# A change to a kernel

A Trainium2 kernel in Tile. Each change is traced through the code before it is run; then its result is given, and at the end why.

## The inputs

From the reference program:

~~~python
D_MODEL = 1024
BATCH = 1
SEQ = 2048
DEPTH = 2
DEC_BATCH = 1
DEC_SEQ = 32
PAST_LEN = 1024
CHUNK = 64
HEAD_DIM = 64
H_A = 8
KV_A = 2
WINDOW_A = 128
N_PREV_A = WINDOW_A // CHUNK
H_B = 8
N_PREV_B = 8
BAND_B = N_PREV_B * CHUNK
MAX_REL = 128
ROPE_THETA = 10000.0
D_LRU = D_MODEL
N_BLOCKS = 16
BLOCK = D_LRU // N_BLOCKS
CONV_W = 4
C_GATE = 8.0
N_AB = (DEPTH + 1) // 2
N_LRU = DEPTH // 2
EPS = 1e-6
PROJ_SIZES = (H_A * HEAD_DIM, KV_A * HEAD_DIM, KV_A * HEAD_DIM, H_A * HEAD_DIM,
              H_B * HEAD_DIM, H_B * HEAD_DIM, H_B * HEAD_DIM, H_B * HEAD_DIM)
IN_AB = sum(PROJ_SIZES)
MIX_AB = (H_A + H_B) * HEAD_DIM
kernel_name = 'hybrid_stream_swa_band_rglru_step'
_drawn_inputs = setup_inputs
def setup_inputs(seed: int = 0) -> dict:
    key = jax.random.key(seed)
    ks = jax.random.split(key, 24)
    wa_rows = min(WINDOW_A, PAST_LEN)
    wb_rows = min(BAND_B, PAST_LEN)
    f32 = jnp.float32
    nrm = lambda k, shape, sc: jax.random.normal(k, shape, f32) * sc
    ac = jax.random.uniform(ks[22], (N_LRU, D_LRU), f32, minval=0.9, maxval=0.999)
    a_base = ac ** (1.0 / C_GATE)
    return {
        'x_prompt': nrm(ks[0], (BATCH, SEQ, D_MODEL), 1.0),
        'x_sample': nrm(ks[1], (DEC_BATCH, DEC_SEQ, D_MODEL), 1.0),
        'cache_a_k': nrm(ks[2], (N_AB, DEC_BATCH, wa_rows, KV_A, HEAD_DIM), 1.0),
        'cache_a_v': nrm(ks[3], (N_AB, DEC_BATCH, wa_rows, KV_A, HEAD_DIM), 1.0),
        'cache_b_k': nrm(ks[4], (N_AB, DEC_BATCH, wb_rows, H_B, HEAD_DIM), 1.0),
        'cache_b_v': nrm(ks[5], (N_AB, DEC_BATCH, wb_rows, H_B, HEAD_DIM), 1.0),
        'state_c_h': nrm(ks[6], (N_LRU, DEC_BATCH, D_LRU), 0.5),
        'state_c_conv': nrm(ks[7], (N_LRU, DEC_BATCH, CONV_W - 1, D_LRU), 1.0),
        'ln_pre': 1.0 + nrm(ks[8], (DEPTH, D_MODEL), 0.05),
        'ln_post': 1.0 + nrm(ks[9], (DEPTH, D_MODEL), 0.05),
        'w_in_ab': nrm(ks[10], (N_AB, D_MODEL, IN_AB), D_MODEL ** -0.5),
        'sinks_a': nrm(ks[11], (N_AB, H_A), 0.5),
        'relpos_b': nrm(ks[12], (N_AB, H_B, 2 * MAX_REL + 1), 0.1),
        'w_out_ab': nrm(ks[13], (N_AB, MIX_AB, D_MODEL), MIX_AB ** -0.5),
        'w_in_c': nrm(ks[14], (N_LRU, D_MODEL, 2 * D_LRU), D_MODEL ** -0.5),
        'conv_c_w': nrm(ks[15], (N_LRU, CONV_W, D_LRU), CONV_W ** -0.5),
        'conv_c_b': nrm(ks[16], (N_LRU, D_LRU), 0.01),
        'gate_c_wa': nrm(ks[17], (N_LRU, N_BLOCKS, BLOCK, BLOCK), BLOCK ** -0.5),
        'gate_c_ba': nrm(ks[18], (N_LRU, D_LRU), 0.01),
        'gate_c_wx': nrm(ks[19], (N_LRU, N_BLOCKS, BLOCK, BLOCK), BLOCK ** -0.5),
        'gate_c_bx': nrm(ks[20], (N_LRU, D_LRU), 0.01),
        'lambda_c': jnp.log(a_base) - jnp.log1p(-a_base),
        'w_out_c': nrm(ks[21], (N_LRU, D_LRU, D_MODEL), D_LRU ** -0.5),
    }
def setup_inputs(seed=0):
    import zlib
    import numpy as np
    out = dict(_drawn_inputs(seed))
    spreads = {}
    factors = {'sinks_a': 8.0, 'gate_c_ba': 23.096, 'gate_c_bx': 8.0}
    for name, (base, spread) in spreads.items():
        noise = np.random.default_rng([zlib.crc32(name.encode()), seed]).standard_normal(out[name].shape)
        drawn = base * np.exp(spread * noise) if base else spread * noise
        out[name] = __import__('jax').numpy.asarray(drawn.astype(out[name].dtype))
    for name, factor in factors.items():
        out[name] = (out[name] * factor).astype(out[name].dtype)
    return out
~~~

## The kernel

This version passes the check below. Parts that the changes do not touch are left out, as marked.

~~~python
from contextlib import ExitStack
import numpy as np
import concourse.bass as bass
import concourse.tile as tile
from concourse import mybir
from concourse._compat import with_exitstack
F32 = mybir.dt.float32
F32R = mybir.dt.float32r
AF = mybir.ActivationFunctionType
OP = mybir.AluOpType
AX = mybir.AxisListType
D = 1024
KT = 8
SEQ = 2048
PAD = 4
DEC = 32
S0 = SEQ + PAD
TOK = S0 + DEC
BLK = 352
T0 = [0, 352, 704, 1056, 1408, 1760]
BW = [352, 352, 352, 352, 352, 324]
NEG = -1.0e30
EPS = 1e-6
BIG = 3.0e38
N0 = 26
NVEC = 14
NWT = 3
CHK = 4
LOOK = {"A": 0.6, "V": 0.6, "G": 0.6, "SP": 1.5, "PE": 0.0}
EPSR = 0.1
PRE = 110.0
PF, PW, PA, PAS, PT = 0, 3, 2, 1, 1.5
VPEN, SPM = 0.0, 0.0
PK, PV = 2, 2
def f32(ap):
    return ap.bitcast(F32)
def _cols(ap):
    n = 1
    for x in ap.shape[1:]:
        n *= x
    return n
class Eng:
    def __init__(self, sch, name, eng):
        self.sch, self.name, self.eng = sch, name, eng
    def __getattr__(self, op):
        fn = getattr(self.eng, op)
        def call(*a, **k):
            k2 = dict(k)
            outs = [k2[x] for x in ("out", "accum_out") if hasattr(k2.get(x), "tensor")]
            aps = [x for x in a if hasattr(x, "tensor")]
            if "out" not in k2:
                outs.append(aps[0])
                aps = aps[1:]
            ins = aps + [v for x, v in k2.items() if x not in ("out", "accum_out") and hasattr(v, "tensor")]
            r = fn(*a, **k)
            self.sch.book(self.name, op, outs, ins, a, k)
            return r
# ... lines 58 to 60 left out
    def __init__(self, eng, ins=(), rings=(), cost=None, func=None):
        self.eng = eng if isinstance(eng, tuple) else (eng,)
        self.ins, self.rings, self.cost, self.func = ins, rings, cost, func
        self.since = None
class Ring:
    def __init__(self, sch, pool, shape, dtype, tag, bufs, halves=False):
        self.sch, self.tag = sch, tag
        ts = [pool.tile(shape, dtype, tag=f"{tag}_{i}", name=f"{tag}_{i}", bufs=1) for i in range(bufs)]
        if halves:
            sch.halves.update(t.tensor.name for t in ts)
            ts = [t[x:x + 64] for t in ts for x in (0, 64)]
        self.idle = [(0.0, i, t) for i, t in enumerate(ts)]
    def when(self, k=0):
        return sorted(x[0] for x in self.idle)[k] if k < len(self.idle) else None
    def get(self):
        x = min(self.idle, key=lambda z: z[:2])
        self.idle.remove(x)
        return x[2]
    def release(self, t):
        n = self.sch.kid(t)
        assert all(self.sch.kid(x[2]) != n for x in self.idle)
        self.idle.append((max(self.sch.w.get(n, 0.0), self.sch.r.get(n, 0.0)), self.sch.n, t))
class Sched:
    def __init__(self):
        self.t = {"PE": 0.0, "A": 0.0, "V": 0.0, "G": 0.0, "SP": 0.0, "DMA": 0.0}
        self.w, self.r, self.key = {}, {}, {}
        self.procs = []
        self.now = 0.0
        self.n = 0
        self.tab = None
        self.halves = set()
    def kid(self, ap):
        n = ap.tensor.name
        return (n, ap.start_partition()) if n in self.halves else n
# ... lines 95 to 147 left out
    def set(self, key, t=None):
        self.key[key] = self.now if t is None else t
    def spawn(self, gen, prio):
        self.n += 1
        p = [prio, self.n, gen, None]
        p[3] = next(gen, None)
        if p[3] is not None:
            self.procs.append(p)
            self.procs.sort(key=lambda q: (q[0], q[1]))
# ... lines 157 to 176 left out
    def pick(self, req):
# ... lines 178 to 182 left out
        best = None
        for i, e in enumerate(req.eng):
            if e == "PE":
                if t <= self.now + EPSR / 2:
# ... lines 187 to 199 left out
    def resume(self, p, e):
        req = p[3]
        tiles = [g.get() for g in req.rings]
        try:
            p[3] = p[2].send((e, tiles) if len(req.eng) > 1 else tiles)
        except StopIteration:
            self.procs.remove(p)
# ... lines 207 to 231 left out
                    if p[3].since is not None:
                        t = max(t, p[3].since + 1.0)
                    nxt = t if nxt is None else min(nxt, t)
                if nxt is None:
                    if until():
                        return
                    raise RuntimeError("stuck: " + "; ".join(
                        f"{p[0]} {p[2].__name__} {p[3].eng} {[x if isinstance(x, tuple) else '' for x in p[3].ins]} "
                        f"{[g.tag for g in p[3].rings if g.when() is None]} line {p[2].gi_frame.f_lineno}" for p in self.procs))
                self.now = max(self.now + 0.01, nxt)
@with_exitstack
def hybrid_kernel(ctx, tc, I, O):
    nc = tc.nc
    sch = Sched()
    V, A, G, PE, SP = [Eng(sch, n, e) for n, e in (("V", nc.vector), ("A", nc.scalar), ("G", nc.gpsimd),
                                                  ("PE", nc.tensor), ("SP", nc.sync))]
    ENG = {"V": V, "A": A, "G": G}
    R, spawn = Req, sch.spawn
    ctx.enter_context(tc.manual_schedule())
    const = ctx.enter_context(tc.tile_pool(name="const", bufs=1))
    dram = ctx.enter_context(tc.tile_pool(name="dram", bufs=1, space=bass.MemoryType.DRAM))
    wp = ctx.enter_context(tc.tile_pool(name="wp", bufs=1))
    hp = ctx.enter_context(tc.tile_pool(name="hp", bufs=1))
    xp = ctx.enter_context(tc.tile_pool(name="xp", bufs=1))
    pacc = ctx.enter_context(tc.tile_pool(name="pacc", bufs=1, space=bass.MemoryType.PSUM))
    pmisc = ctx.enter_context(tc.tile_pool(name="pmisc", bufs=1, space=bass.MemoryType.PSUM))
    def ring(pool, shape, tag, bufs, dtype=F32):
        return Ring(sch, pool, shape, dtype, tag, bufs)
    def dt(name, shape):
        return dram.tile(shape, F32, name=name, tag=name)
    kA, qA = dt("kA", [2, 128, TOK]), dt("qA", [2, 512, TOK])
    kB, qB = dt("kB", [2, 512, TOK]), dt("qB", [2, 512, TOK])
    kAs, kBs = dt("kAs", [2, 128, 160]), dt("kBs", [2, 512, 544])
    vA = dt("vA", [TOK, 2, 128])
    vB = [dt(f"vB{p}", [TOK, 2, 128]) for p in range(4)]
    vAs, vBs = dt("vAs", [160, 2, 128]), dt("vBs", [544, 8, 128])
    oT, zT, x2T = dt("oT", [D, TOK]), dt("zT", [D, TOK]), dt("x2T", [D, TOK])
    WSEQ = []
    for b in range(3):
        WSEQ += [I["w0"][i] for i in range(N0)]
    for b in range(3):
        WSEQ += [I["wo0"][i] for i in range(8)]
    for b in range(3):
        WSEQ += [I["w1"][i] for i in range(16)]
        WSEQ += [I["wo1"][i] for i in range(8)]
    WSEQ += [I["wo1"][i] for i in range(8)]
    wstr = ring(wp, [128, KT, 128], "wst", 2)
    whr, wlr = ring(wp, [128, KT, 128], "wh", NWT, F32R), ring(wp, [128, KT, 128], "wl", NWT, F32R)
    wst, wt = {}, {}
    def w_load():
        for i, src in list(enumerate(WSEQ))[2:]:
            t, = yield R("SP", rings=[wstr])
            SP.dma_start(out=t.rearrange("p k c -> p (k c)"), in_=src)
            wst[i] = t
            sch.set(("wst", i))
    def w_split():
        for i in range(2, len(WSEQ)):
            e, (h, l) = yield R(("A", "V"), [("wst", i), lambda: sch.w.get(wst[i].tensor.name)], [whr, wlr], cost=(0.95, 0.6))
            s = wst.pop(i)
            if e == "A":
                A.copy(h, s)
            else:
                V.tensor_copy(h, s)
            e, _ = yield R(("V", "G"), [h], cost=(1.14, 2.3))
            ENG[e].tensor_tensor(l, s, f32(h), OP.subtract)
            wstr.release(s)
            wt[i] = (h, l)
            sch.set(("W", i), sch.w[l.tensor.name])
    def w_done(i):
        h, l = wt.pop(i)
        whr.release(h)
        wlr.release(l)
    def ct(name, shape, d=F32):
        return const.tile(shape, d, name=name, tag=name)
    vec = ct("vec", [128, NVEC, 8])
    ident = ct("ident", [128, 128])
    ones = ct("ones", [128, 128])
    V.memset(ones, 1.0)
    epsT = ct("epsT", [128, 1])
    V.memset(epsT, EPS)
    warm = ct("warm", [128, 1])
    A.activation(warm, epsT, AF.Sqrt)
    sk = ct("sk", [128, 8])
    nsk = ct("nsk", [128, 8])
    stc = ct("stc", [128, 8, 3])
    amask = ct("amask", [128, 256])
    V.memset(amask, 0.0)
    V.memset(amask[0:64, 192:256], NEG)
    V.memset(amask[64:128, 0:64], NEG)
    hist = ct("hist", [128, 8, 3])
    V.memset(hist, 0.0)
    hcar = ct("hcar", [128, 8])
    V.memset(hcar, 0.0)
    zpad = ct("zpad", [128, 8, PAD])
    V.memset(zpad, 0.0)
    hsmp = ct("hsmp", [128, 8])
    csmp = ct("csmp", [128, 8, 3])
    c4 = ct("c4", [128, 8])
    cm2 = ct("cm2", [128, 8])
    hba = ct("hba", [128, 8])
    hbx = ct("hbx", [128, 8])
    LN_PRE, LN_POST, CW, CB, BA, BX, LAM, H0 = 0, 2, 4, 8, 9, 10, 11, 12
    def late_consts():
        yield R("SP")
        SP.dma_start(out=stc, in_=I["stc"])
        SP.dma_start(out=oT[:, SEQ:S0].rearrange("(k p) t -> p k t", p=128), in_=zpad)
        V.tensor_scalar(hba, vec[:, BA], 0.5, None, OP.mult)
        V.tensor_scalar(hbx, vec[:, BX], 0.5, None, OP.mult)
        lam = vec[:, LAM]
        e, z, z2, q, m = [ct(f"lg{i}", [128, 8]) for i in range(5)]
        yield R("V")
        V.tensor_scalar(e, lam, -1.0, None, OP.mult)
        V.tensor_tensor(e, lam, e, OP.max)
        yield R("A", [e], func="exp")
        A.activation(e, e, AF.Exp, scale=-1.0)
        yield R("V", [e])
        V.tensor_scalar(z, e, 2.0, None, OP.add)
        V.reciprocal(z, z)
        V.tensor_tensor(z, z, e, OP.mult)
        V.tensor_tensor(z2, z, z, OP.mult)
        V.tensor_scalar(q, z2, 1.0 / 19.0, None, OP.mult)
        for n in (17, 15, 13, 11, 9, 7, 5, 3):
            yield R("V", [q])
            V.scalar_tensor_tensor(q, q, 1.0 / n, z2, OP.add, OP.mult)
        yield R("V", [q])
        V.scalar_tensor_tensor(q, q, 1.0, z, OP.add, OP.mult)
        V.tensor_scalar(m, lam, 0.0, None, OP.min)
        V.scalar_tensor_tensor(m, q, -2.0, m, OP.mult, OP.add)
        V.tensor_scalar(c4, m, 4.0, None, OP.mult)
        V.tensor_scalar(cm2, m, -2.0, None, OP.mult)
    RT = [(hp.tile([128, KT, 704], F32R, name="r0h", tag="r0h"), hp.tile([128, KT, 704], F32R, name="r0l", tag="r0l")), None]
    xtr = ring(xp, [128, KT, 176], "xt", 2)
    xrr = ring(xp, [128, KT, 176], "xr", 1)
    sqr = ring(xp, [128, KT // 2, 176], "sq", 1)
    ssr = ring(xp, [128, BLK], "ss", 2)
    rr_ = ring(xp, [128, BLK], "r", 1)
    accr = ring(pacc, [128, 512], "acc", 2)
    psr_ = ring(pmisc, [128, 512], "misc", 1)
    def hk(ri, bi, w):
        h, l = RT[ri]
        o = bi * BLK
        return lambda k: (h[:, k, o:o + w], l[:, k, o:o + w])
    def x_load(xt, src, t0, w):
        SP.dma_start(out=xt[:, :, :w], in_=src[:, t0:t0 + w].rearrange("(k p) t -> p k t", p=128))
    def subs(blk):
        w = BW[blk] // 2
        return [(0, w), (w, w)]
    def cells_of(b):
        return [(bi, T0[2 * b + bi] + off, bi * BLK + off, w) for bi in range(2) for off, w in subs(2 * b + bi)]
    def split_R(xt, w, ri, col, ins=()):
        hh, hl = RT[ri]
        cs = slice(col, col + w)
        yield R("A", [xt] + list(ins))
        A.copy(hh[:, :, cs], xt[:, :, :w])
        th = sch.t["A"] + 0.13
        ends = []
        for ks in (slice(0, 4), slice(4, 8)):
            e, _ = yield R(("V", "G"), [lambda: th], cost=(0.8, 1.63))
            ENG[e].tensor_tensor(hl[:, ks, cs], xt[:, ks, :w], f32(hh[:, ks, cs]), OP.subtract)
            ends.append(sch.t[e] + 0.13)
        return max(ends)
    def norm_ps(ps, parts, w):
        for i, x in enumerate(parts):
            PE.matmul(ps[:, :w], ones, x[:, :w], start=i == 0, stop=i == len(parts) - 1)
    def norm_proc(src, b, gi, ri, key, rings, free=None, after=None, src_ready=(), then=None, blocks=(0, 1)):
        if after is not None:
            yield R("SP", [lambda: after])
        cells = cells_of(b)
        def block(bi, xs):
            cc = cells[2 * bi:2 * bi + 2]
            sa, sb = yield R("A", [xs[0]], [ssr, ssr])
            offs = [0, cc[0][3]]
            tot = cc[0][3] + cc[1][3]
            for x, (_, _, _, w), o in zip(xs, cc, offs):
                for ss, ks in ((sa, slice(0, 4)), (sb, slice(4, 8))):
                    sq, = yield R("A", [x], [sqr])
                    A.activation(sq[:, :, :w], x[:, ks, :w], AF.Square)
                    yield R("V", [sq])
                    V.tensor_reduce(ss[:, o:o + w], sq[:, :, :w].rearrange("p k t -> p t k"), AX.X, OP.add)
                    sqr.release(sq)
            ps, = yield R("PE", [sa, sb], [psr_])
            norm_ps(ps, [sa, sb], tot)
            ssr.release(sa)
            ssr.release(sb)
            r, = yield R("A", [ps], [rr_], func="sqrt")
            A.activation(r[:, :tot], ps[:, :tot], AF.Sqrt, bias=epsT, scale=1.0 / D)
            psr_.release(ps)
            for x, (_, _, _, w), o in zip(xs, cc, offs):
                yield R("V", [r])
                V.reciprocal(r[:, o:o + w], r[:, o:o + w])
                for k0 in (0, 4):
# ... lines 423 to 428 left out
        def load(i, g):
            xs[i], = yield R("SP", src_ready, [g])
            x_load(xs[i], src, cells[i][1], cells[i][3])
        early = len(rings) == len(idx)
        for i, g in zip(idx, rings):
            yield from load(i, g)
        if early:
            for bi in blocks:
                yield from block(bi, [xs[2 * bi], xs[2 * bi + 1]])
        for bi in blocks:
            ii = (2 * bi, 2 * bi + 1)
            if not early:
                if bi == 1:
                    for i, g in zip(ii, rings):
                        yield from load(i, g)
                yield from block(bi, [xs[i] for i in ii])
# ... lines 445 to 451 left out
    def first_block():
        cells = cells_of(0)[:2]
        xs = xtr.get(), xtr.get()
        x_load(xs[0], I["xT"], cells[0][1], 176)
        SP.dma_start(out=vec, in_=I["vec"])
        x_load(xs[1], I["xT"], cells[1][1], 176)
        for i in range(2):
            wst[i] = wstr.get()
            SP.dma_start(out=wst[i].rearrange("p k c -> p (k c)"), in_=WSEQ[i])
        sa, sb, r = ssr.get(), ssr.get(), rr_.get()
        cs = [slice(o, o + w) for _, _, o, w in cells]
        kv = 5
        for i in range(2):
            for ss, ks in ((sa, slice(0, 4)), (sb, slice(4, 8))):
                sq = sqr.get()
                A.activation(sq, xs[i][:, ks], AF.Square)
                V.tensor_reduce(ss[:, cs[i]], sq.rearrange("p k t -> p t k"), AX.X, OP.add)
                sqr.release(sq)
            for k in range(kv, KT):
                G.tensor_scalar(xs[i][:, k], xs[i][:, k], vec[:, LN_PRE, k:k + 1], None, OP.mult)
        hh, hl = RT[0]
        for i in range(2):
            ps = psr_.get()
            norm_ps(ps, [sa[:, cs[i]], sb[:, cs[i]]], 176)
            A.activation(r[:, cs[i]], ps[:, :176], AF.Sqrt, bias=epsT, scale=1.0 / D)
            psr_.release(ps)
        for i in range(2):
            c = cs[i]
            V.reciprocal(r[:, c], r[:, c])
            for k in range(kv):
                V.scalar_tensor_tensor(xs[i][:, k], xs[i][:, k], vec[:, LN_PRE, k:k + 1], r[:, c], OP.mult, OP.mult)
            G.tensor_tensor(xs[i][:, kv:], xs[i][:, kv:], r[:, None, c].to_broadcast([128, KT - kv, 176]), OP.mult)
            A.copy(hh[:, :kv, c], xs[i][:, :kv])
            A.copy(hh[:, kv:, c], xs[i][:, kv:])
            V.tensor_tensor(hl[:, :kv, c], xs[i][:, :kv], f32(hh[:, :kv, c]), OP.subtract)
            G.tensor_tensor(hl[:, kv:, c], xs[i][:, kv:], f32(hh[:, kv:, c]), OP.subtract)
            xtr.release(xs[i])
            h, l = whr.get(), wlr.get()
            A.copy(h, wst[i])
            (G if i == 0 else V).tensor_tensor(l, wst[i], f32(h), OP.subtract)
            wstr.release(wst.pop(i))
            wt[i] = (h, l)
            sch.set(("W", i), sch.w[l.tensor.name])
        ssr.release(sa)
        ssr.release(sb)
        rr_.release(r)
        sch.set((("h", 0), 0), max(sch.t[e] for e in "AVG") + 0.13)
    def y_proc(b, ri, key, free=None, then=None):
# ... lines 500 to 502 left out
        def load():
            _, t0, _, w, k0 = todo[len(cur)]
            x, = yield R("SP", [("o", min(b + 1, 2)), ("z", b)], [xtr])
            for j, src in enumerate((oT, zT)):
                SP.dma_start(out=x[:, 4 * j:4 * j + 4, :w],
                             in_=src[k0 * 128:k0 * 128 + 512, t0:t0 + w].rearrange("(k p) t -> p k t", p=128))
            cur.append(x)
        yield from load()
        for n, (bi, t0, col, w, k0) in enumerate(todo):
            x = cur[n]
            o = x[:, 0:4, :w]
            e, _ = yield R(("V", "G"), [x], cost=(0.8, 1.63))
            ENG[e].tensor_tensor(o, o, x[:, 4:8, :w], OP.mult)
            if n < 7:
                yield from load()
            ks, cs = slice(k0, k0 + 4), slice(col, col + w)
            yield R("A", [x] + ([(free, bi)] if free else []))
            A.copy(hh[:, ks, cs], o)
            th = sch.t["A"] + 0.13
            e, _ = yield R(("V", "G"), [lambda: th], cost=(0.8, 1.63))
            ENG[e].tensor_tensor(hl[:, ks, cs], o, f32(hh[:, ks, cs]), OP.subtract)
            xtr.release(x)
            if n % 4 == 3:
                sch.set((key, bi), max(sch.t["V"], sch.t["G"]) + 0.13)
        if then:
            then()
    def mm_list(Wt, hkf, ks=range(KT)):
        h, l = Wt
        ops = []
        for k in ks:
            hh, hl = hkf(k)
            ops += [(h[:, k], hh), (h[:, k], hl), (l[:, k], hh)]
        return ops
    def mm_run(acc, w, ops, first=True, last=True, o=0, keys=None):
        n = len(ops)
        for i, (a, m) in enumerate(ops):
            if i % CHK == 0 and (i or keys):
                yield R("PE", [keys[i // 3]] if keys else ())
            PE.matmul(acc[:, o:o + w], a, m[:, o:o + w], start=first and i == 0, stop=last and i == n - 1)
    P = ExitStack()
    sp = P.enter_context(tc.tile_pool(name="stg", bufs=1))
    ap = P.enter_context(tc.tile_pool(name="att", bufs=1))
    pS = P.enter_context(tc.tile_pool(name="pS", bufs=1, space=bass.MemoryType.PSUM))
    pT = P.enter_context(tc.tile_pool(name="pT", bufs=1, space=bass.MemoryType.PSUM))
    pO = P.enter_context(tc.tile_pool(name="pO", bufs=1, space=bass.MemoryType.PSUM))
# ... lines 548 to 553 left out
    def ct_done(b, c):
        n, t = ctn.get((b, c), (0, 0.0))
        n, t = n + 1, max(t, sch.dma_end)
        ctn[(b, c)] = (n, t)
    def need(b, cs):
        def f():
            t = 0.0
            for c in cs:
                for x in range(b + 1):
                    n, u = ctn.get((x, c), (0, 0.0))
                    if n < 2:
                        return None
                    t = max(t, u)
            return t
        return f
    def split2(src, w):
        e, (hl,) = yield R(("A", "V"), [src], [srr], cost=(0.36, 0.25))
        hi, lo = hl[:, 0], hl[:, 1]
        if e == "A":
            A.copy(hi[:, :w], src[:, :w])
        else:
            V.tensor_copy(hi[:, :w], src[:, :w])
        e, _ = yield R(("V", "G"), [hi], cost=(0.43, 0.89))
        ENG[e].tensor_tensor(lo[:, :w], src[:, :w], f32(hi[:, :w]), OP.subtract)
        return hl
    def cs_proc(b):
        t, = yield R("SP", rings=[xcr])
        v = []
        for bi in range(2):
            blk = 2 * b + bi
            cst, snt = [t[:, 4 * bi + 2 * x:4 * bi + 2 * x + 2].rearrange("p k t -> p (k t)") for x in range(2)]
            SP.dma_start(out=cst[:, :BW[blk]], in_=I["cos"][:, T0[blk]:T0[blk] + BW[blk]])
            SP.dma_start(out=snt[:, :BW[blk]], in_=I["sin"][:, T0[blk]:T0[blk] + BW[blk]])
            v.append((cst, snt))
        xct[b] = [t, v, 0]
        sch.set(("cs", b), sch.dma_end)
    def cs_use(b):
        xct[b][2] += 1
        if xct[b][2] == 6:
            xcr.release(xct[b][0])
    def fin_ka(b, bi, acc):
# ... lines 595 to 605 left out
        E = ENG[e]
# ... lines 607 to 631 left out
    def fin_v(b, c, bi, acc):
# ... lines 633 to 640 left out
        ps, = yield R("PE", [st], [psr_])
# ... lines 642 to 645 left out
        vst, = yield R("A", [ps], [vsr])
        pvs = [(np_, j0, j1, ps[:np_, j0 * 128:j1 * 128].rearrange("p (j h d) -> p j h d", h=2, d=64))
               for np_, j0, j1 in ((128, 0, 2), (n3, 2, 3))]
        for np_, j0, j1, pv in pvs:
            A.copy(vst[:np_, j0:j1, :, 0:64], pv)
        yield R("V", [vst])
        for np_, j0, j1, pv in pvs:
            V.tensor_tensor(vst[:np_, j0:j1, :, 64:128], pv, f32(vst[:np_, j0:j1, :, 0:64]), OP.subtract)
        if tail:
            vf, vg = yield R("V", [ps], [sr, sr])
# ... lines 656 to 685 left out
    def fin_q1(b, c, bi, acc):
        w = BW[2 * b + bi]
        st, = yield R("A", [acc], [sr])
        A.activation(st[:, :w], acc[:, :w], AF.Copy, scale=0.125)
        accr.release(acc)
        q1s[(b, c, bi)] = st
        sch.set(("q1", b, c, bi), sch.w[st.tensor.name])
# ... lines 693 to 723 left out
    def fin_kq(b, c, bi, acc):
# ... lines 725 to 729 left out
        p = (c - 6) // 3
        rows = slice(p * 128, (p + 1) * 128)
        isk = c % 3 == 0
        hl, = yield R("A", [acc], [srr])
# ... lines 734 to 745 left out
        yield R("SP", [lo])
        SP.dma_start(out=dst[:, rows, sl].rearrange("x r t -> r x t"), in_=f32(hl[:, :, :w]))
        if isk and smp:
            SP.dma_start(out=kBs[:, rows, 512:544].rearrange("x r t -> r x t"), in_=f32(hl[:, :, w - DEC:w]))
        ct_done(b, c)
        if isk and tail:
# ... lines 752 to 754 left out
            yield R("SP", [kf])
            SP.dma_start(out=O["bkp"][rows, o:o + e - a], in_=kf[:, a:e])
            if smp:
                SP.dma_start(out=O["bks"][rows, 480:512], in_=kf[:, w - DEC:w])
            sr.release(kf)
        srr.release(hl)
    zn = {}
    def fin_z(b, c, bi, acc):
        blk = 2 * b + bi
        w, t0 = BW[blk], T0[blk]
        rows = slice((c - 18) * 128, (c - 17) * 128)
        tz, = yield R("A", [acc], [sr], func="exp")
        A.activation(tz[:, :w], acc[:, :w], AF.Tanh, scale=0.5)
# ... lines 768 to 770 left out
        yield R("SP", [tz])
        SP.dma_start(out=zT[rows, t0:t0 + w], in_=tz[:, :w])
        sr.release(tz)
        zn[b] = zn.get(b, 0) + 1
        if zn[b] == 16:
            sch.set(("z", b), sch.dma_end)
    def finish(b, c, bi, acc):
        if c == 0:
            return fin_ka(b, bi, acc)
        if c == 1 or (6 <= c < 18 and c % 3 == 1):
            return fin_v(b, c, bi, acc)
        if c in (2, 4):
            return fin_q1(b, c, bi, acc)
        if c in (3, 5):
            return fin_q2(b, c, bi, acc)
        if c < 18:
            return fin_kq(b, c, bi, acc)
        return fin_z(b, c, bi, acc)
# ... lines 789 to 793 left out
                def then(b=b):
                    spawn(cs_proc(b + 1), 0)
# ... lines 796 to 804 left out
                    w_done(i)
                if c == N0 - 1:
                    sch.set((("P", b), bi), sch.t["PE"])
                if b == 2 and c == 20 and bi == 0:
                    spawn(y_proc(0, 0, ("y", 0), ("P", 2)), 3)
    Sr = ring(pS, [128, 512], "S", 2)
    Tr = ring(pT, [128, 4, 128], "T", 2)
    Or = ring(pO, [128, 512], "O", 1)
    kkr = ring(ap, [128, 1280], "kk", 2, F32R)
    qar, qbr = ring(ap, [128, 1024], "qa", 2, F32R), ring(ap, [128, 1024], "qb", 2, F32R)
    vtr = ring(ap, [128, 10, 128], "vt", 2, F32R)
    bir = ring(ap, [128, 640], "bias", 2)
    ptr = ring(ap, [128, 1024], "pt", 3)
    phr, plr = ring(ap, [128, 10, 128], "ph", 2, F32R), ring(ap, [128, 10, 128], "pl", 2, F32R)
    otr = Ring(sch, ap, [128, 512], F32, "ot", 2, halves=True)
    nmr, smr, rr4 = ring(ap, [128, 4], "nm", 4), ring(ap, [128, 4], "ssm", 4), ring(ap, [128, 4], "rr", 4)
    class Run:
        def __init__(self, need, kq, v, units, bias=None, nb=128):
            self.nb = nb
            self.need, self.kq, self.v, self.units, self.bias = need, kq, v, units, bias
            self.t = {}
            self.nq = self.nv = len(units)
        def q_done(self):
            self.nq -= 1
            if not self.nq:
                for g, n in ((kkr, "kk"), (qar, "qa"), (qbr, "qb")):
                    g.release(self.t[n])
        def b_done(self):
            self.nv2 = getattr(self, "nv2", len(self.units)) - 1
            if not self.nv2:
                bir.release(self.t["bias"])
        def v_done(self, n=1):
            self.nv -= n
            if not self.nv:
                vtr.release(self.t["vt"])
    def kq_proc():
        for n, run in enumerate(runs):
            g = [kkr, qar, qbr] + ([bir] if run.bias is not None else [])
            ts = yield R("SP", [run.need], g)
            run.t.update(zip(("kk", "qa", "qb", "bias"), ts))
            ksrc, nk, qsrc, nq = run.kq
            SP.dma_start(out=f32(run.t["kk"][:, :nk]), in_=ksrc)
            qh, ql = qsrc(0), qsrc(1)
            oh, ol = f32(run.t["qa"][:, :nq]), f32(run.t["qb"][:64, :nq])
            if len(qh.shape) == 3:
                for x, o in ((qh, oh[:64]), (qh, oh[64:]), (ql, ol)):
                    SP.dma_start(out=o.rearrange("p (j n) -> p j n", j=x.shape[1]), in_=x)
            else:
                SP.dma_start(out=oh, in_=qh[None].to_broadcast([2, 64, nq]))
                SP.dma_start(out=ol, in_=ql)
            if run.bias is not None:
                SP.dma_start(out=run.t["bias"][:run.nb], in_=I["rel"][run.bias, :run.nb])
            for u in run.units:
                spawn(u(run), PAS if len(run.units) == 1 else PA)
    def v_proc():
        for n, run in enumerate(runs):
            t, = yield R("SP", [run.need], [vtr])
            run.t["vt"] = t
            run.v(t)
            sch.set(("vt", id(run)), sch.dma_end)
    def soft(run, np_, groups, out, sink=None):
        kq = [run.t["kk"], run.t["qa"], run.t["qb"]]
        ex = [run.t["bias"]] if run.bias is not None else []
        pt = nm = ss = r = None
        left = [len(groups)]
        sch.n += 1
        uid = ("tt", sch.n)
        o0 = 0
        def reduce(ps, pieces, o0):
            yield R("V", [ps] + ex)
            o = 0
            for i, (_, ks, bv, j) in enumerate(pieces):
                n = ks.stop - ks.start
                V.tensor_tensor_reduce(out=pt[:np_, o0 + o:o0 + o + n], in0=ps[:np_, o:o + n], in1=bv, scale=-1.0,
                                       scalar=BIG if sink is None else nsk[:np_, sink + j:sink + j + 1],
                                       op0=OP.add, op1=OP.min, accum_out=nm[:np_, j:j + 1])
                o += n
            Sr.release(ps)
            left[0] -= 1
            if not left[0]:
                if run.bias is not None:
                    run.b_done()
                if sink is None and len(groups) == 2:
                    V.tensor_tensor(nm[:np_, 0:1], nm[:np_, 0:1], nm[:np_, 1:2], OP.min)
                if sink is not None:
                    V.tensor_tensor(r[:np_], sk[:np_, sink:sink + 4], nm[:np_], OP.add)
                sch.set(uid, sch.t["V"] + 0.13)
        for gi, pieces in enumerate(groups):
            if gi:
                ps, = yield R("PE", kq, [Sr])
            else:
                ps, pt, nm, ss, r = yield R("PE", kq, [Sr, ptr, nmr, smr, rr4])
            o = 0
            for qs, ks, _, _ in pieces:
                n = ks.stop - ks.start
                for x, (q, rows) in enumerate(zip(kq[1:], (128, 64))):
                    PE.matmul(ps[:np_, o:o + n], q[:rows, qs], run.t["kk"][:rows, ks], start=x == 0, stop=x == 1)
                o += n
            spawn(reduce(ps, pieces, o0), PT)
            o0 += o
        run.q_done()
        yield R("A", [uid], func="exp")
        for j, (o, n) in enumerate(out):
            x = pt[:np_, o:o + n]
            A.activation(x, x, AF.Exp, bias=nm[:np_, j:j + 1], scale=-1.0, accum_out=ss[:np_, j:j + 1])
        if sink is not None:
            A.activation(r[:np_], r[:np_], AF.Exp)
        yield R("V", [ss, r])
        nj = len(out)
        if sink is not None:
            V.tensor_tensor(r[:np_], r[:np_], ss[:np_], OP.add)
            V.reciprocal(r[:np_, :nj], r[:np_, :nj])
        else:
            V.reciprocal(r[:np_, :nj], ss[:np_, :nj])
        n = sum(x[1] for x in out)
        e, _ = yield R(("V", "G"), [r], cost=(0.06 + n * 0.00053, 0.1 + n * 0.00106))
        for j, (o, w) in enumerate(out):
            x = pt[:np_, o:o + w]
            ENG[e].tensor_scalar(x, x, r[:np_, j:j + 1], 0.5, OP.mult, OP.mult)
        for g, t in ((nmr, nm), (smr, ss), (rr4, r)):
            g.release(t)
        return pt
    def transp(pt, blocks, ph, pl, n0=0):
        for part in blocks:
            psT, = yield R("PE", [pt], [Tr])
            for i, (cols, np_, src_np) in enumerate(part[0]):
                PE.transpose(psT[:np_, i, :src_np], pt[:src_np, cols], ident[:src_np, :src_np])
            if part is blocks[-1]:
                ptr.release(pt)
            yield R("A", [psT])
            A.copy(part[1](ph), part[2](psT))
            yield R("V", [psT, ph])
            V.tensor_tensor(part[1](pl), part[2](psT), f32(part[1](ph)), OP.subtract)
            Tr.release(psT)
    on = {}
    def evac_O(b, ps, n, dst, view=None):
        ot, = yield R("A", [ps], [otr])
        x = ot.start_partition()
        A.copy(ot[:, :n], ps[64 - x:128 - x, :n])
        yield R("V", [ot])
        V.tensor_tensor(ot[:, :n], ps[x:x + 64, :n], ot[:, :n], OP.add)
        Or.release(ps)
        yield R("SP", [ot])
        SP.dma_start(out=dst, in_=view(ot) if view else ot[:, :n])
        otr.release(ot)
        on[b] = on.get(b, 0) + 1
        if on[b] == len(THT[b]) * 2 + len(THT[b]) * 4 + (10 if b == 2 else 0):
            sch.set(("o", b), sch.dma_end)
    def load_v(src, n0):
        return lambda t: SP.dma_start(out=f32(t[:, :n0]), in_=src.rearrange("(m p) d -> p m d", p=128))
    def run_B(b, h, tiles):
        t0, t1 = tiles[0], tiles[-1] + 1
        m0 = max(0, t0 - 4)
        p, j = h // 2, h % 2
        nkt = t1 - m0
        hr = slice(h * 64, h * 64 + 64)
        pair = {}
        def unit(t):
            i = (t - t0) % 2
            nt = min(5, t + 1)
            n = nt * 128
            np_ = 2 if nt == 5 else 1
            pw = n // np_
            def proc(run):
                c0 = (t + 1 - nt - m0) * 128
                b0 = 640 - n
                pt = yield from soft(run, 128, [[(slice((t - t0) * 128, (t - t0 + 1) * 128), slice(c0 + a * pw, c0 + (a + 1) * pw),
                                                  run.t["bias"][:, b0 + a * pw:b0 + (a + 1) * pw], a)] for a in range(np_)], [(0, n)])
                if i == 0:
                    ph, pl = yield R("PE", [pt], [phr, plr])
                    pair[t // 2] = ph, pl
                    sch.set(("pair", id(run), t // 2))
                else:
                    yield R("PE", [pt, ("pair", id(run), t // 2)])
                    ph, pl = pair[t // 2]
                yield from transp(pt, [([(slice((nt - 1 - d) * 128, (nt - d) * 128), 128, 128) for d in range(d0, d1)],
                                        lambda x, d0=d0, d1=d1: x.rearrange("p (d i) c -> p d i c", i=2)[:, d0:d1, i],
                                        lambda x, d0=d0, d1=d1: x[:, :d1 - d0])
                                       for d0, d1 in (((0, 3), (3, nt)) if nt > 3 else ((0, nt),))], ph, pl)
                if i == 0:
                    return
                ta = t - 1
                ms = [ta] + [m for m in range(max(0, ta - 4), t + 1) if m != ta]
                cnt, tot = 0, 2 * len(ms)
                for x in (ph, pl):
                    if x is ph:
                        po, = yield R("PE", [ph, ("vt", id(run))], [Or])
                    else:
                        yield R("PE", [pl])
                    for m in ms:
                        cnt += 1
                        d = ta - m
# ... lines 997 to 1045 left out
    def with_cache(f):
        def g():
            t = f()
            c = sch.key.get(("cache",))
            return None if t is None or c is None else max(t, c)
        return g
# ... lines 1052 to 1054 left out
        def v(t):
            SP.dma_start(out=f32(t[:, :4]), in_=vBs[0:512, h].rearrange("(m p) d -> p m d", p=128))
            SP.dma_start(out=f32(t[:DEC, 4]), in_=vBs[512:544, h])
        def proc(run):
            pt = yield from soft(run, DEC, [[(slice(0, DEC), slice(a * 272, (a + 1) * 272),
                                              run.t["bias"][:DEC, a * 272:(a + 1) * 272], a)] for a in range(2)], [(0, 544)])
            ph, pl = yield R("PE", [pt], [phr, plr])
            yield from transp(pt, [([(slice(m * 128, m * 128 + 128), 128, DEC) for m in range(4)],
                                    lambda x: x[:, 0:4, 0:DEC], lambda x: x[:, 0:4, 0:DEC]),
                                   ([(slice(512, 544), DEC, DEC)], lambda x: x[:DEC, 4, 0:DEC], lambda x: x[:DEC, 0, 0:DEC])], ph, pl)
            k = 0
            for x in (ph, pl):
                if x is ph:
                    po, = yield R("PE", [ph, ("vt", id(run))], [Or])
                else:
                    yield R("PE", [pl])
                for m in range(5):
                    n = 128 if m < 4 else DEC
                    rhs = x[:n, m, 0:DEC]
                    PE.matmul(po[:, :DEC], run.t["vt"][:n, m], rhs, start=k == 0, stop=k == 9)
                    k += 1
            phr.release(ph)
            plr.release(pl)
            run.v_done()
            yield from evac_O(2, po, DEC, oT[512 + h * 64:512 + h * 64 + 64, S0:TOK])
        return Run(with_cache(need(2, (6 + 3 * p, 7 + 3 * p, 8 + 3 * p))),
                   (kBs[:, hr, 0:544], 544, lambda x: qB[x, hr, S0:TOK], DEC), v, [proc], h, DEC)
    def run_As(g):
        def v(t):
            SP.dma_start(out=f32(t[:, 0]), in_=vAs[0:128, g])
            SP.dma_start(out=f32(t[:DEC, 1]), in_=vAs[128:160, g])
        def proc(run):
            pt = yield from soft(run, DEC, [[(slice(j * DEC, (j + 1) * DEC), slice(0, 160), amask[:DEC, 0:160], j) for j in jj]
                                            for jj in ((0, 1), (2, 3))], [(j * 160, 160) for j in range(4)], 4 * g)
            ph, pl = yield R("PE", [pt], [phr, plr])
            yield from transp(pt, [([(slice(j * 160 + o, j * 160 + o + n), n, DEC) for j in range(4)],
                                    lambda x, n=n, s=s: x[:n, s].rearrange("p (j c) -> p j c", j=4),
                                    lambda x, n=n: x[:n, :, 0:DEC]) for o, n, s in ((0, 128, 0), (128, DEC, 4))], ph, pl)
            k = 0
            for x in (ph, pl):
                if x is ph:
                    po, = yield R("PE", [ph, ("vt", id(run))], [Or])
                else:
                    yield R("PE", [pl])
                for n, s, m in ((128, 0, 0), (DEC, 4, 1)):
                    PE.matmul(po[:, :128], run.t["vt"][:n, m], x[:n, s], start=k == 0, stop=k == 3)
                    k += 1
            phr.release(ph)
            plr.release(pl)
            run.v_done()
            yield from evac_O(2, po, 128, oT[g * 256:(g + 1) * 256, S0:TOK].rearrange("(j d) n -> d j n", j=4),
                              lambda ot: ot[:, :128].rearrange("d (j n) -> d j n", j=4))
        return Run(with_cache(need(2, (0, 1, 3 + 2 * g))),
                   (kAs[:, g * 64:g * 64 + 64, 0:160], 160,
                    lambda x: qA[x, g * 256:(g + 1) * 256, S0:TOK].rearrange("(j r) n -> r j n", j=4), 4 * DEC), v, [proc])
    THT = [range(0, 4), range(4, 10), range(10, 16)]
    runs = []
    for b in range(3):
        ts = list(THT[b])
        for g in range(2):
            for t in ts[::2]:
                runs.append(run_A(b, g, t))
            if b == 2:
                runs.append(run_As(g))
        for h in range(8):
            runs.append(run_B(b, h, ts))
            if b == 2 and h:
                runs.append(run_Bs(h - 1))
        if b == 2:
            runs.append(run_Bs(7))
    def cache_proc(after):
        yield R("SP", [lambda: after])
        SP.dma_start(out=O["bks"][:, 0:480], in_=I["cbk"][:, DEC:512])
        SP.dma_start(out=O["bvs"][0:480], in_=I["cbv"][DEC:512])
        SP.dma_start(out=O["aks"][:, 0:96], in_=I["cak"][:, DEC:128])
        SP.dma_start(out=O["avs"][0:96], in_=I["cav"][DEC:128])
        jobs = []
        for i in range(4):
            rows = slice(i * 128, i * 128 + 128)
            for j in range(2):
                cs, hs = slice(j * 256, j * 256 + 256), slice(j * 4, j * 4 + 4)
                jobs.append((I["cbk"][rows, cs], 256, lambda x, rows=rows, cs=cs: kBs[x, rows, cs], None))
                jobs.append((I["cbv"][rows, cs], 256, lambda x, rows=rows, hs=hs: vBs[rows, hs, x * 64:x * 64 + 64], 4))
        jobs.append((I["cak"], 128, lambda x: kAs[x, :, 0:128], None))
        jobs.append((I["cav"], 128, lambda x: vAs[0:128, :, x * 64:x * 64 + 64], 2))
        for src, n, dst, hd in jobs:
            t, = yield R("SP", rings=[sr])
            SP.dma_start(out=t[:, :n], in_=src)
            hl = yield from split2(t, n)
            sr.release(t)
            yield R("SP", [hl])
            for x in range(2):
                s_ = f32(hl[:, x, :n])
                SP.dma_start(out=dst(x), in_=s_ if hd is None else s_.rearrange("p (h d) -> p h d", h=hd))
            srr.release(hl)
        sch.set(("cache",), sch.dma_end)
        return
    first_block()
    SP.dma_start(out=ident, in_=I["ident"])
    SP.dma_start(out=sk, in_=I["sk"])
    V.tensor_scalar(nsk, sk, -1.0, None, OP.mult)
    def first_rest():
        yield from norm_proc(I["xT"], 0, LN_PRE, 0, ("h", 0), [xtr, xtr], blocks=(1,))
    sch.now = sch.t["PE"]
    spawn(w_load(), PW)
    spawn(w_split(), PW)
    spawn(first_rest(), 0)
    spawn(cs_proc(0), 0)
    spawn(kq_proc(), PK)
    spawn(v_proc(), PV)
    spawn(dense_P(), 9)
    spawn(late_consts(), 4)
    spawn(cache_proc(sch.now + 150.0), 4)
    weights = ("w_load", "w_split")
    sch.run(lambda: all(p[2].__name__ in weights for p in sch.procs))
    P.close()
    Q = ctx.enter_context(ExitStack())
    ry = Q.enter_context(tc.tile_pool(name="ry", bufs=1, reuse_waits="tile"))
    mp = Q.enter_context(tc.tile_pool(name="mp", bufs=1, reuse_waits="tile"))
    cp = Q.enter_context(tc.tile_pool(name="cp", bufs=1, reuse_waits="tile"))
    pac3 = Q.enter_context(tc.tile_pool(name="pac3", bufs=1, space=bass.MemoryType.PSUM))
    pg2 = Q.enter_context(tc.tile_pool(name="pg2", bufs=1, space=bass.MemoryType.PSUM))
    RT[1] = (ry.tile([128, KT, 704], F32R, name="r1h", tag="r1h"), ry.tile([128, KT, 704], F32R, name="r1l", tag="r1l"))
    W3 = [704, 704, 676]
    ac3 = ring(pac3, [128, 512], "acc3", 1)
    ac3.idle += accr.idle
    gr = [ring(pg2, [128, 2, 512], f"g{x}", 1) for x in range(2)]
    mr, sar, r2r = ring(mp, [128, KT, BLK], "m", 2), ring(mp, [128, BLK], "sacc", 2), ring(mp, [128, BLK], "r", 1)
    tzr = ring(cp, [128, BLK], "tz", 2)
    x2n = {}
    class Out:
        def __init__(self, b, bi, residual, gi, dst, final):
            self.b, self.bi, self.residual, self.gi, self.dst, self.final = b, bi, residual, gi, dst, final
            self.m = self.sa = None
            self.n, self.left = 0, 2 if final and bi == 1 else 1
    def fin_out(S, c, acc, rel, cs):
        if c == 0:
            S.m, S.sa = yield R("A", [acc], [mr, sar])
            sch.set(("m", id(S)))
        else:
            yield R("A", [acc, ("m", id(S))])
        A.activation(S.m[:, c, cs], acc[:, cs], AF.Copy, scale=vec[:, S.gi, c:c + 1])
        if c == 0:
            A.activation(S.sa[:, cs], acc[:, cs], AF.Square)
            rel()
            sch.set(("sa", id(S)))
            return
        s2, = yield R("A", [acc], [tzr])
        A.activation(s2[:, cs], acc[:, cs], AF.Square)
        rel()
        if c < 7:
            e, _ = yield R(("G", "V"), [s2, ("sa", id(S))], cost=(0.89, 0.43))
            ENG[e].tensor_tensor(S.sa[:, cs], S.sa[:, cs], s2[:, cs], OP.add)
            tzr.release(s2)
            S.n += 1
            if S.n == 6:
                sch.set(("sum", id(S)), sch.t[e] + 0.13)
            return
        blk = 2 * S.b + S.bi
        m, half = S.m, S.final and S.bi == 1
        pieces = [(o, sw) for o, sw in subs(blk) if cs.start <= o < cs.stop]
        xg = xtr if S.final else xrr
        ps, = yield R("PE", [s2, ("sum", id(S))], [psr_])
        norm_ps(ps, [S.sa[:, cs], s2[:, cs]], cs.stop - cs.start)
        tzr.release(s2)
        rg = rr_ if half and cs.start else r2r
        r, = yield R("A", [ps], [rg], func="sqrt")
        A.activation(r[:, cs], ps[:, :cs.stop - cs.start], AF.Sqrt, bias=epsT, scale=1.0 / D)
        psr_.release(ps)
        for o, sw in pieces:
            cc = slice(o, o + sw)
            yield R("V", [r])
            V.reciprocal(r[:, cc], r[:, cc])
            parts = (slice(0, 5), slice(5, 8))
            for ks in parts:
                nk = ks.stop - ks.start
                e, _ = yield R(("V", "G"), [r], cost=(0.2 * nk, 0.42 * nk))
                ENG[e].tensor_tensor(m[:, ks, cc], m[:, ks, cc], r[:, None, cc].to_broadcast([128, nk, sw]), OP.mult)
            for ks in parts:
                nk = ks.stop - ks.start
                e, _ = yield R(("V", "G"), [m, lambda o=o: S.xk.get(o)], cost=(0.2 * nk, 0.42 * nk))
                xt = S.xt[o]
                ENG[e].tensor_tensor(m[:, ks, cc], m[:, ks, cc], xt[:, ks, :sw], OP.add)
            yield R("SP", [m])
            SP.dma_start(out=S.dst[:, T0[blk] + o:T0[blk] + o + sw].rearrange("(k p) t -> p k t", p=128), in_=m[:, :, cc])
            S.xg.release(xt)
            x2n[S.dst is x2T, S.b] = x2n.get((S.dst is x2T, S.b), 0) + 1
            if x2n[S.dst is x2T, S.b] == 4:
                sch.set(("x2" if S.dst is x2T else "y2", S.b), sch.dma_end)
        rg.release(r)
        S.left -= 1
        if not S.left:
            mr.release(m)
            sar.release(S.sa)
    def res_load(S):
        S.xg = xtr if S.final else xrr
        S.xt, S.xk = {}, {}
        for o, sw in subs(2 * S.b + S.bi):
            xt, = yield R("SP", rings=[S.xg])
            x_load(xt, S.residual, T0[2 * S.b + S.bi] + o, sw)
            S.xt[o] = xt
            S.xk[o] = sch.dma_end
    class Twice:
        def __init__(self, g, t):
            self.g, self.t, self.n = g, t, 0
        def __call__(self):
            self.n += 1
            if self.n == 2:
                self.g.release(self.t)
    def out_part(b, base, ri, residual, gi, dst, ykey, late=False, late_m=False, final=False):
# ... lines 1265 to 1268 left out
        pre = []
        for n, (c, bi, wi) in enumerate(order):
            w = BW[2 * b + bi]
            if late_m and c < 2:
# ... lines 1273 to 1330 left out
    def in_part(b, base, ri, yi):
# ... lines 1332 to 1381 left out
            def act_ps(out, p, *a, **k):
                if b < 2:
                    A.activation(out[:, :704].rearrange("p (a c) -> p a c", a=2), p[:, :, :BLK], *a, **k)
                else:
                    A.activation(out[:, 0:BLK], p[:, 0, :BLK], *a, **k)
                    A.activation(out[:, BLK:Wd], p[:, 1, :BW[5]], *a, **k)
# ... lines 1388 to 1447 left out
        order = order[:-1] + [("x", 7), ("z", 5), ("z", 6), ("z", 7)]
        for wi, (kind, c) in enumerate(order):
            for bi in range(2):
                w = BW[2 * b + bi]
# ... lines 1452 to 1459 left out
        def y2():
            spawn(y_proc(2, 0, ("y", 2), ("O", base), then=n0), 3)
        def n0():
            spawn(norm_proc(x2T, 0, LN_PRE + 1, 1, (1, 0), [xtr, xtr], free=("O", base + 8), src_ready=[("x2", 0)]), 3)
# ... lines 1464 to 1495 left out
def _wtiles(w, cols):
    return np.ascontiguousarray(np.stack(
        [w[:, c].reshape(8, 128, 128).transpose(1, 0, 2).reshape(128, 1024) for c in cols]))
def _layout(inputs):
# ... lines 1500 to 1511 left out
    for c in range(8):
        for x, nm in enumerate(("gate_c_wa", "gate_c_wx")):
            for j in range(2):
                gw[c, j * 64:j * 64 + 64, x, j * 64:j * 64 + 64] = a[nm][0, 2 * c + j]
# ... lines 1516 to 1528 left out
    cos = np.tile(np.cos(ang).astype(f), (4, 1))
    sin = np.tile(np.sin(ang).astype(f), (4, 1))
# ... lines 1531 to 1546 left out
_OUTS = {"yT": (1024, TOK), "akp": (128, 128), "avp": (128, 128), "bkp": (512, 512), "bvp": (512, 512),
         "aks": (128, 128), "avs": (128, 128), "bks": (512, 512), "bvs": (512, 512),
         "chp": (128, 8), "chs": (128, 8), "ccp": (128, 8, 3), "ccs": (128, 8, 3)}
def kernel(**inputs):
# ... lines 1551 to 1554 left out
    I = {n: nc.dram_tensor(n + "_in", v.shape, mybir.dt.from_np(v.dtype), kind="ExternalInput").ap()
         for n, v in arrays.items()}
    O = {n: nc.dram_tensor(n + "_out", s, F32, kind="ExternalOutput").ap() for n, s in _OUTS.items()}
# ... lines 1558 to 1563 left out
    def kT(x, h, n):
        return c(x.reshape(h, 64, n).transpose(2, 0, 1))[None, None]
    def vv(x, h, n):
        return c(x.reshape(n, h, 64))[None, None]
    def ch(x):
        return c(x.T.reshape(1, 1, 1024))
    def cc(x):
        return c(x.transpose(2, 1, 0).reshape(1, 1, 3, 1024))
# ... lines 1572 to 1577 left out
~~~

## The check

Each version is built for the chip and then run in the instruction-level simulator with its race detector on. The run must end, and the outputs must be finite and agree with the reference within bounds. A version can fail by a data race, a semaphore race, a deadlock, NaN or inf, wrong values, a read of memory that it has not written, or a refusal by the build. The simulator fills memory that was never written with NaN and refuses most reads of bytes that still belong to an earlier tile. Tile gives a tile its slot at its first write; tiles of one tag take their slots in the order in which the code first writes them, while other ready work may be reordered; a deadlock over slots is found when the kernel is built. The race detector takes semaphore waits and drains, with what follows from them, as order. Queue order serves between TensorE's matmuls and transposes, except in the row-tile case below; on another engine it does not order a compute instruction's write after an earlier compute instruction's read, whatever the distance. It also counts as data races, when nothing orders them, two engines on one PSUM bank and 32-partition quadrant, reads included; two matmuls from different row tiles of one tiling mode into one bank and quadrant; and two Pool instructions in which different Q7 cores both read or both write the same 16 partitions, the cores being counted from each operand's start partition. A wait on an engine's compute instruction covers its earlier compute instructions. Most reads of SBUF or PSUM bytes last written under another tensor's name are refused, padding included.

## Change 1, to the kernel above

~~~diff
--- before.py
+++ after.py
@@ -897,8 +897,8 @@
             o = 0
             for qs, ks, _, _ in pieces:
                 n = ks.stop - ks.start
-                for x, (q, rows) in enumerate(zip(kq[1:], (128, 64))):
-                    PE.matmul(ps[:np_, o:o + n], q[:rows, qs], run.t["kk"][:rows, ks], start=x == 0, stop=x == 1)
+                for x, q in enumerate(kq[1:]):
+                    PE.matmul(ps[:np_, o:o + n], q[:, qs], run.t["kk"][:, ks], start=x == 0, stop=x == 1)
                 o += n
             spawn(reduce(ps, pieces, o0), PT)
             o0 += o
~~~

### Trace

1. The diff has one hunk, in `soft`. The loop over `zip(kq[1:], (128, 64))` becomes a loop over `kq[1:]`. The row limit `[:rows]` is dropped from both matmul operands, `q` and `run.t["kk"]`. For x=0 the operands are `qa` and `kk`, whose limit was already 128. For x=1 they are `qb` and `kk`, and the partition range grows from 0-63 to 0-127. The output slice `ps[:np_, o:o + n]`, the start and stop flags, the pool tags and the yields are unchanged.

2. x=0: `qar` holds `[128, 1024]` F32R tiles, so `q[:, qs]` and `q[:128, qs]` name the same bytes. The same holds for `kk`, `[128, 1280]`. Nothing changes here.

3. x=1, shapes: `qb` comes from `ring(ap, [128, 1024], "qb", 2, F32R)`, so `q[:, qs]` has 128 partitions and `run.t["kk"][:, ks]` also has 128. The contraction sizes match at K=128. Output partitions stay at np_ (128, or 32 for the sample runs), and columns stay at n. Take run_Bs: a=0 gives ks 0:272 and a=1 gives 272:544, o = 0 then 272, all inside one 512-column bank. Both operands are F32R in SBUF. The operands are legal.

4. Does `kk` have all 128 partitions? `SP.dma_start(out=f32(run.t["kk"][:, :nk]), in_=ksrc)` writes every partition. For run_Bs ksrc is `kBs[:, hr, 0:544]`, 2×64 rows, so partitions 0-63 hold the high part and 64-127 the low part. x=0 and the neighbouring first matmul already read all of them. `kk` closes.

5. Who writes `qb` partitions 64-127? The writes in `kq_proc` start from `oh, ol = f32(run.t["qa"][:, :nq]), f32(run.t["qb"][:64, :nq])`.
 - Three-dimensional branch (run_As): `for x, o in ((qh, oh[:64]), (qh, oh[64:]), (ql, ol))`. `qa` gets both halves; `qb` gets one DMA into `ol`, partitions 0-63.
 - Other branch (run_Bs, with `qB[x, hr, S0:TOK]`): `oh` is filled by `qh[None].to_broadcast([2, 64, nq])`, 128 partitions; `SP.dma_start(out=ol, in_=ql)` fills 64.
 Both branches stop at partition 63 whatever nq is. Every entry of `runs` passes through this loop, so run_A and run_B, whose bodies are wholly or partly left out, take one of the two branches as well.

6. Could another line fill that half? `qbr` appears in its definition, in `g = [kkr, qar, qbr]` and in the release in `q_done`; no memset on it is printed. `first_block` memsets nothing in the `att` pool, and the printed memsets go to `const` tiles. Ring creation calls `pool.tile` and writes nothing. The left-out part of run_A and run_B builds Run objects whose K and Q travel as `run.kq` sources; no printed line shows them writing `qb`.

7. Could the bytes hold earlier finite data? `att` is opened in P while `const`, `wp`, `hp` and `xp` are all still open, and `P.close()` comes only after `sch.run`. No SBUF pool has closed before it in the printed code, so its space was not used before. The two `qb` slots are separate tags, `qb_0` and `qb_1`, each bufs=1, and every reuse writes partitions 0-63 again. First trip, a middle trip and last trip are alike: partitions 64-127 are unwritten each time.

8. What does the read do? The second matmul of the very first piece of the first run (b=0, `run_A(0, 0, 0)`) takes `qb[64:128, qs]`, never written and filled with NaN. It contracts these with the low part of K in `kk[64:128]`, accumulating into `ps`. `reduce` would then take the NaN scores into `pt`, and the exponentials would follow. Were the bytes finite, the sum would gain a stray product; the old 64-row limit gave only ql·kh there.

9. Remaining places: ordering. The `kk` read of partitions 64-127 waits on the same DMA as x=0. The release in `q_done` follows the matmuls as before. The matmul of x=1 moves from row tile height 64 to 128, as x=0, both on TensorE into one bank, in program order as the Trainium skill states. No race is added.

10. Weighing: the read of the unwritten half of `qb` is certain on every schedule and happens at the first attention tile. NaN in the scores is its consequence, met after it. Forecast: the run is expected to fail on a read of memory never written, with NaN as the second possibility for how it shows.

Verdict before the run: it reads memory that it has not written, or goes out of bounds (chance of passing: 2 in 100).

### Result

The version read memory that it had not written, or went out of bounds.

~~~text
RuntimeError: Attempt to read data for sbuf tensor qb_0_176 (id: 57) accessed memory that's partially uninitialized
~~~

## Trying a fix

Steps 5 and 8 already found this fault. The message names `qb_0_176`, the first `qbr` slot, as partially uninitialized: partitions 64-127, read by `q[:, qs]`. A repair can supply zeros there once per slot, since later DMAs into `ol` stop at partition 63; zeros cancel the extra product.

~~~diff
--- before.py
+++ after.py
@@ -1151,4 +1151,6 @@
         return
     first_block()
+    for qz in qbr.idle:
+        V.tensor_copy(qz[2][64:128], zpad[64:128, 0, 0:1].to_broadcast([64, 1024]))
     SP.dma_start(out=ident, in_=I["ident"])
     SP.dma_start(out=sk, in_=I["sk"])
~~~

Both slots get zeros over all 1024 columns before any run starts, and no later write touches partitions 64-127, so the second matmul adds zero times the finite low part of K. The tiles exist already, so space does not grow. The risks are the broadcast source of `tensor_copy` and two more booked Vector instructions, which shift the planned order slightly. The output keeps dtype F32R, as the other copies do. A pass is likely. Chance of passing: 87 in 100.

The patched version passed the check.

The pass confirms that zeros in partitions 64-127 of both `qb` slots, written once from `zpad`, are enough; the patched version was not run on a chip. The patch cures the fault and keeps the full-height matmul, giving up no part of the change, at the price of two Vector copies. Zeroing that half in `kq_proc` for each run would also serve, but would repeat the write. The numerical bounds held with the added zero product.

## Why change 1 failed

The check's rule decides the case: a matmul's read of bytes that were never written is refused, whatever the product would have been. Before the change the pair `(128, 64)` stopped the second matmul at the last partition that the loads fill.

A chip would be harmed unless the left-over bytes happened to be zero: by the Trainium skill a matmul computes `lhsT.T @ rhs`, so whatever sits in that half would be multiplied with `kk[64:128]` and added to every score. Not run on a chip.

The trace in hindsight. The forecast was right. Step 5 decided it. Step 3 is false where it says of run_Bs "o = 0 then 272, all inside one 512-column bank". Its list comprehension makes two groups of one piece each, and `o = 0` is set anew per group, each with its own `Sr` tile, so o is 0 both times; only `o0` becomes 272. One bank would not hold 272 + 272 = 544 columns. The finding is untouched. Step 6 rested in part on the left-out bodies of run_A and run_B; the message confirms only that nothing had filled all of the bytes read by the time of the refused read. The order of outcomes in step 10, the refused read before any NaN, is settled too. The patched version passed with that half zeroed, which leaves no second fault that the check finds.

To carry over. When a change widens a matmul's partition range, list every writer of the added partitions of both operands, for each slot of the ring. Every added partition must have been written before the matmul reads it, by a load or by a fill, and the products that it adds must be wanted or zero.
